# A change to a kernel

A Trainium2 kernel in raw Bass. Each change is traced through the code before it is run; then its result is given, and at the end why.

## The inputs

From the reference program:

~~~python
D_MODEL = 1024
BATCH = 1
SEQ = 256
DEPTH = 1
DEC_BATCH = 8
DEC_SEQ = 4
PAST_LEN = 2048
PAGE_SIZE = 128
ML_H = 4
ML_DK = 128
ML_DV = 128
ML_W = ML_H * ML_DV
MLSTM_CHUNK = 64
GD_H = 4
GD_DK = 128
GD_DV = 128
GD_W = GD_H * GD_DV
GD_CONV_CH = 2 * GD_H * GD_DK + GD_W
CONV_W = 4
GDN_CHUNK = 64
XA_H = 4
XA_DH = 128
XA_W = XA_H * XA_DH
MEM_LEN = 256
N_GROUPS = 4
EXPERTS_PER_GROUP = 4
N_EXPERTS = N_GROUPS * EXPERTS_PER_GROUP
TOP_K_IN_GROUP = 2
D_EXPERT = 512
EPS = 1e-6
IN_SIZES = (ML_H * ML_DK, ML_H * ML_DK, ML_W, ML_H, ML_H, ML_W,
            GD_CONV_CH, GD_H, GD_H, GD_W,
            XA_W,
            D_MODEL, D_MODEL, D_MODEL)
N_IN = sum(IN_SIZES)
kernel_name = 'hybrid_mlstm_gdn_memxattn_hmoe_step'
~~~

The reference program's inputs, by name, type and shape:

~~~text
x_prompt: float32 [1, 256, 1024]
x_sample: float32 [8, 4, 1024]
mem_prompt: float32 [1, 256, 1024]
cache_mem_k: float32 [1, 8, 256, 4, 128]
cache_mem_v: float32 [1, 8, 256, 4, 128]
state_mlstm_C: float32 [1, 8, 4, 128, 128]
state_mlstm_n: float32 [1, 8, 4, 128]
state_mlstm_m: float32 [1, 8, 4]
state_gdn_S: float32 [1, 8, 4, 128, 128]
state_gdn_conv: float32 [1, 8, 3, 1536]
norm_mix: float32 [1, 1024]
w_in: float32 [1, 1024, 7696]
b_igate: float32 [1, 4]
b_fgate: float32 [1, 4]
mlstm_norm: float32 [1, 512]
conv_w: float32 [1, 4, 1536]
a_log: float32 [1, 4]
dt_bias: float32 [1, 4]
gdn_norm: float32 [1, 128]
mem_norm: float32 [1, 1024]
w_mem_kv: float32 [1, 1024, 1024]
w_br_mlstm: float32 [1, 512, 1024]
w_br_gdn: float32 [1, 512, 1024]
w_br_xattn: float32 [1, 512, 1024]
w_out: float32 [1, 1024, 1024]
norm_ffn: float32 [1, 1024]
w_router_group: float32 [1, 1024, 4]
b_router_group: float32 [1, 4]
w_router_expert: float32 [1, 1024, 16]
b_router_expert: float32 [1, 16]
w_exp_gate: float32 [1, 16, 1024, 512]
w_exp_up: float32 [1, 16, 1024, 512]
w_exp_down: float32 [1, 16, 512, 1024]
final_norm: float32 [1024]
~~~

## The kernel

This version passes the check below. Parts that the changes do not touch are left out, as marked.

~~~python
from contextlib import ExitStack
import numpy as np
import concourse.bass as bass
from concourse import mybir
F32 = mybir.dt.float32
I32 = mybir.dt.int32
ALU = mybir.AluOpType
ACT = mybir.ActivationFunctionType
AX = mybir.AxisListType
D = 1024
KD = D // 128
SEQ, NB, DS = 256, 8, 4
NS = NB * DS
T = SEQ + NS
TILES = [(0, 128), (128, 128), (SEQ, NS)]
# ... lines 16 to 25 left out
G, EG = 4, 4
E = G * EG
SLOTS = 64
EPS = 1e-6
NEG = -1e30
RING, UNIT = 6, 4096
# ... lines 32 to 35 left out
PASSES = -(-T // SLOTS)
# ... lines 37 to 45 left out
C_ID, C_NEGP, C_NEGS, C_LVL = 0, 128, 256, 288
C_SEL = C_LVL + LEVELS * 128
C_BROW = C_SEL + H * 128
C_BCOL = C_BROW + NB * NS
C_IOTA = C_BCOL + NB
C_TRI = C_IOTA + SLOTS
C_FIRST = C_TRI + 128
C_N = C_FIRST + 3 * EG
C_RST = C_N
# ... lines 55 to 61 stand in the diff
    t[:, C_ID:C_ID + 128] = s == l
    t[:, C_NEGP:C_NEGP + 128] = np.where((s // L == l // L) & (s <= l), 0, NEG)
    t[:NS, C_NEGS:C_NEGS + NS] = np.where((s // DS == l // DS) & (s <= l), 0, NEG)[:NS, :NS]
# ... lines 65 to 78 left out
def bc(ap, *shape):
    return ap.to_broadcast(list(shape))
def build(nc, a, out):
    ctx = ExitStack()
    def sb(name, *shape):
        return ctx.enter_context(nc.sbuf_tensor(name, list(shape), F32))
    def sem(name):
        return ctx.enter_context(nc.semaphore(name))
    ring = sb("ring", 128, RING, UNIT)
    cst = sb("cst", 128, C_N)
# ... lines 89 to 94 left out
    PS = ctx.enter_context(nc.psum_tensor("PS", [128, 8, 512], F32))
    ident = cst[:, C_ID:C_ID + 128]
# ... lines 97 to 107 left out
    def place(start, *shape):
        n = int(np.prod(shape[1:]))
        assert start + n <= ARENA, (start, shape)
        v = arena[0:shape[0], start:start + n]
        if len(shape) == 3:
            v = v.rearrange("p (a b) -> p a b", b=shape[2])
        if len(shape) == 4:
            v = v.rearrange("p (a b c) -> p a b c", b=shape[2], c=shape[3])
        return v, start + n
# ... lines 117 to 133 left out
    rst = tiny(128, 3)
    negmax = tiny(128, H)
    psumx = tiny(128, H)
    COL_RS, COL_W, COL_IW, COL_EN, COL_G, COL_B, COL_EG, COL_KD = range(8)
    full = [sem(f"full{b}") for b in range(8)]
    free = [sem(f"free{b}") for b in range(8)]
# ... lines 140 to 150 left out
    def dstep(ins):
        steps["dve"] += 1
        ins.then_inc(dve_step, 1)
        nc.vector.wait_ge(dve_step, steps["dve"])
# ... lines 155 to 158 left out
    S = {}
    def sg(name):
        if name not in S:
            S[name] = sem(name)
        return S[name]
# ... lines 164 to 189 left out
    B0 = p
# ... lines 191 to 195 left out
    M0 = p
# ... lines 197 to 263 left out
    kds = cst[0:NS, C_SEL:C_SEL + W]
    vns = cst[0:NS, C_LVL + 256:C_LVL + 256 + W]
    Ss[0], q = spare(S0_, 128, NB, DH)
    Ss[1], q = spare(q, 128, NB, DH)
    Ss[2], q = spare(0, 128, NB, DH)
    Ss[3], q = spare(q, 128, NB, DH)
    vnb[1], q = spare(q, NS, NB, DH)
    x2, p = place(ARENA - 3 * D, 128, 3, D)
    sid = ctx.enter_context(nc.sbuf_tensor("sid", [128, 6], mybir.dt.uint32))
    xrows = nc.dram_tensor("moe_in", (E * SLOTS, D), F32, kind="Internal").ap()
    zrows = nc.dram_tensor("moe_out", (E * SLOTS, D), F32, kind="Internal").ap()
    hT_flat = hT[:, :, :].rearrange("p a b -> p (a b)")
    PAIR_STEP = B1
    h2p, p = place(B0, 128, 3, D)
    assert p <= PAIR_STEP
    x2T = hT[:, :, :]
    hg, p = place(M0, 128, KD, 4 * SLOTS)
    assert PAIR_STEP + UNIT <= M0 and p <= ARENA - 3 * D
# ... lines 282 to 288 stand in the diff
    actb = brT[0][:, :, :].rearrange("p a b -> p (a b)")[:, 512:1024].rearrange("p (a b) -> p a b", a=2)
    actT = [brT[0][:, :, :].rearrange("p a b -> p (a b)")[:, 256 * j:256 * j + 256] for j in range(2)]
# ... lines 291 to 305 stand in the diff
    rtmp = tiny(128, 3, 4)
    rt1 = tiny(128, 12, 3)
    msk = tiny(128, 3, E)
    not_in = tiny(128, 3, EG)[:, :, 0:2 * FIRST_PAIRS]
    first_rank = tiny(128, 3, EG)[:, :, 0:2 * FIRST_PAIRS]
    rkm = tiny(128, 3, E)
    le4 = tiny(128, 3, E)
# ... lines 313 to 339 left out
    for kind, j, n in (("br", 0, 0), ("gate", 0, 0), ("gate", 0, 1), ("gate", 2, 0), ("br", 2, 0), ("gate", 2, 1),
                       ("gate", 1, 0), ("gate", 1, 1), ("br", 1, 0)):
# ... lines 342 to 354 left out
    def unit(name):
        return ring[:, unit_no[name] % RING0, :]
    GROUP = [("xT", j, (5, 6, 7, 5)[j]) for j in range(4)] + [("gu", e, e % 2) for e in range(4)]
    GROUP += [("aT", e, 2) for e in range(4)] + [("dn", j, 3 + j % 2) for j in range(4)]
    g_uses, g_count = {}, [0] * 8
# ... lines 360 to 368 stand in the diff
                   for s_ in range(8)]
    def pair_no(kind, e, g):
        return 6 * g + G_PAIRS.index(("gu", e) if kind in "gu" else ("d", e // 2))
    def gslot(kind, e, g):
        return PAIR_SLOTS[pair_no(kind, e, g) % NPAIR] + ((kind == "u") if kind in "gu" else e % 2)
    def gunits(s_):
        if s_ < RING:
            return ring[:, s_:s_ + 2, :]
        return arena[:, 0:2 * PAIR_STEP].rearrange("p (a b) -> p a b", a=2)[:, :, 0:UNIT]
    def gunit(kind, e, g):
        s_ = gslot(kind, e, g)
        return ring[:, s_, :] if s_ < RING else arena[:, (s_ - RING) * PAIR_STEP:(s_ - RING) * PAIR_STEP + UNIT]
    def pair_rows(rows, pr_, g):
        r = SLOTS * (EG * g + 2 * pr_)
        return rows[r:r + 2 * SLOTS, :]
    def z_written(pr_, p, g):
        return sg(f"z_out{pr_}"), Z_SIGNALS[pr_] * p + 16 * g
    def gready(kind, e, p, g):
        s_ = gslot(kind, e, g)
        before = slot_before[s_] // RING0 + 1
# ... lines 389 to 395 stand in the diff
    def gtaken(kind, j, p, g):
        b, n = g_order(kind, j, p, g)
        return free[b], n
    def moved(kind, j, p, g):
        b, n = g_order(kind, j, p, g)
        return free[b], n + 1
    def gbank(kind, j):
        return PS[:, g_uses[(kind, j)][0], :]
    def gfull(kind, j):
        return full[g_uses[(kind, j)][0]]
    def gfree(kind, j):
        return free[g_uses[(kind, j)][0]]
# ... lines 408 to 413 left out
    def _(pe):
        def use(name, b):
            uses[name] = (b, count[b])
            if count[b]:
                pe.wait_ge(free[b], count[b])
# ... lines 419 to 434 left out
        pe.transpose(o[:, 0:NV], vrow, ident[0:NV, 0:NV]).then_inc(full[6], 1)
        pe.wait_ge(sg("xin4"), 16)
        turn_rows(4, (2, 3))
        def samples(o, src, chunks, w, done):
# ... lines 439 to 442 left out
            ins.then_inc(done, 1)
# ... lines 444 to 456 left out
        pe.wait_ge(*taken(("xT", 4, 1)))
# ... lines 458 to 485 left out
        pe.wait_ge(*taken(("xT", 2, 1)))
# ... lines 487 to 544 left out
        for t, (t0, n) in enumerate(TILES):
# ... lines 546 to 617 left out
        pe.transpose(o[0:NB * H + H, 0:128], nst, ident).then_inc(full[3], 1)
# ... lines 619 to 645 left out
        for t, (t0, n) in enumerate(TILES):
# ... lines 647 to 710 left out
        pe.transpose(o[:, 0:128], hcs, ident).then_inc(full[7], 1)
# ... lines 712 to 763 left out
        for t, (t0, n) in enumerate(TILES):
# ... lines 765 to 894 left out
        def turn_mixed(t, hf):
# ... lines 896 to 898 left out
            if t == 2:
                pe.transpose(o[:, 0:128], mixs[:, hf, :], ident).then_inc(full[hf], 1)
# ... lines 901 to 906 left out
        for nn in range(2):
# ... lines 908 to 934 left out
        def keep_busy(n):
            pe.wait_ge(free[3], count[3])
# ... lines 937 to 959 left out
        pe.wait_ge(sg("msk"), 1)
        pe.wait_ge(sg("ones"), 1)
        o = use("rank", 2)
        for t, (t0, n) in enumerate(TILES):
# ... lines 964 to 967 left out
        for u, (t0, n) in enumerate(TILES):
# ... lines 969 to 973 left out
        def pick_rows(pr_):
            pe.wait_ge(sg("h2p"), 3)
            pe.wait_ge(sg("pick"), pr_ + 1)
            for hf in range(2):
                pe.wait_ge(*gtaken("xT", 2 * pr_ + hf, 0, 0))
# ... lines 979 to 984 left out
                ins.then_inc(gfull("xT", 2 * pr_ + hf), 1)
        def turn_slots(pr_, p, g):
# ... lines 987 to 989 left out
            pe.wait_ge(*((sg(f"xg{pr_}"), 16 * (3 * p + g)) if g else
                         (sg(f"xf{pr_}"), 16 * (p + (pr_ >= FIRST_PAIRS)))))
            for hf in range(2):
                pe.wait_ge(*gtaken("xT", 2 * pr_ + hf, p, g))
                o = gbank("xT", 2 * pr_ + hf)
                for c in range(4):
                    ins = pe.transpose(o[:, 128 * c:128 * c + 128],
                                       xg[pr_][:, 512 * hf + 128 * c:512 * hf + 128 * c + 128], ident)
                ins.then_inc(gfull("xT", 2 * pr_ + hf), 1)
        def group(p, g):
            if g == 0:
                turn_slots(0, p, 0)
            for e in range(EG):
# ... lines 1003 to 1008 stand in the diff
                    turn_act(0, p, g)
                    turn_act(1, p, g)
                if e == 3 and g < G - 1:
                    turn_slots(1, p, g + 1)
# ... lines 1013 to 1019 stand in the diff
            pe.wait_ge(*gtaken("gu", e, p, g))
            o = gbank("gu", e)
            w = gunits(gslot("g", e, g))
            for k in range(KD):
                if e % 2 == 0 and k % 4 == 0:
                    pe.wait_ge(*moved("xT", e + k // 4, p, g))
# ... lines 1026 to 1030 left out
        def turn_act(e, p, g):
            pe.wait_ge(sg("act"), (4 * p + g) * 4 + (e + 1))
            pe.wait_ge(*gtaken("aT", e, p, g))
            o = gbank("aT", e)
# ... lines 1035 to 1044 stand in the diff
                    for x in range(2):
                        pe.wait_ge(*gready("d", 2 * pr_ + x, p, g))
                pe.wait_ge(*gtaken("dn", 2 * pr_ + nn, p, g))
                o = gbank("dn", 2 * pr_ + nn)
                for c in range(4):
                    hf, cc = c // 2, c % 2
                    for x in range(2):
                        w = gunit("d", 2 * pr_ + x, g)[:, D * c + 512 * nn:D * c + 512 * nn + 512]
                        ins = pe.matmul(o[64 * x:64 * x + 64, :],
                                        actT[2 * pr_ + x][:, 128 * cc + 64 * hf:128 * cc + 64 * hf + 64], w,
                                        start=(c == 0), stop=(c == 3))
                ins.then_inc(gfull("dn", 2 * pr_ + nn), 1)
# ... lines 1057 to 1065 left out
    def _(sp):
# ... lines 1067 to 1069 left out
        sp.dma_start(ident, a["table"][:, C_ID:C_ID + 128]).then_inc(sg("id_in"), 16)
        for j in (3, 4):
            sp.dma_start(xin[:, j, :], a["mem_prompt"][0, 128 * (j - 3):128 * (j - 2), :]).then_inc(sg(f"xin{j}"), 16)
        r = 0
        for x, n in ((a["norm_mix"][0], KD), (a["mem_norm"][0], KD), (a["mlstm_norm"][0], H),
                     (a["gdn_norm"][0], 1), (a["norm_ffn"][0], KD)):
            sp.dma_start(vrow[r:r + n, :], x.rearrange("(r c) -> r c", c=128)).then_inc(sg("vrow_in"), 16)
# ... lines 1077 to 1082 left out
        for j, (t0, n) in enumerate(TILES):
            x = a["x_prompt"][0, t0:t0 + n, :] if j < 2 else a["x_sample"].rearrange("b s d -> (b s) d")
            sp.dma_start(xin[0:n, j, :], x).then_inc(sg(f"xin{j}"), 16)
        load_unit(1, *units[1])
        sp.dma_start(cst[:, C_NEGP:C_N], a["table"][:, C_NEGP:C_N]).then_inc(sg("cst_in"), 16)
# ... lines 1088 to 1092 left out
        def last_reader(q, p):
            g, j = divmod(q, 6)
            kind, e = G_PAIRS[j]
            return gfilled("gu", e, p, g) if kind == "gu" else gfilled("dn", 2 * e + 1, p, g)
        def load_pair(q, p):
            first = isinstance(p, int)
            g, j = divmod(q, 6)
            kind, e = G_PAIRS[j]
            s_ = PAIR_SLOTS[q % NPAIR]
            if q >= NPAIR:
                sp.wait_ge(*last_reader(q - NPAIR, p))
            elif not first:
                sp.wait_ge(*last_reader(q - NPAIR + 6 * G, p - 1))
            elif s_ == 4:
                sp.wait_ge(sg("Ss_out"), 16 * H)
            elif s_ == 6:
                sp.wait_ge(*filled(("hbT", 2)))
                sp.wait_ge(sg("kv_out"), 32)
            else:
                for x in (s_, s_ + 1):
                    sp.wait_ge(*filled(unit_last[units[slot_before[x]][0]]))
            for kd_, ex in ((("g", e), ("u", e)) if kind == "gu" else (("d", 2 * e), ("d", 2 * e + 1))):
# ... lines 1115 to 1120 left out
                if q == 6 * G - 1:
                    sp.dma_start(dst[:, :, 0:512], src[:, :, 0:512]).then_inc(sg("d_half"), 16)
                else:
                    sp.dma_start(dst, src).then_inc(ring_full[gslot(kd_, ex, g)], 16)
            if q == NPAIR - 1:
                sp.wait_ge(sg("x_out"), 96 * (p + 1))
                for pr_ in range(FIRST_PAIRS if first else 0, 2):
                    sp.dma_start(xg[pr_], pair_rows(xrows, pr_, 0)).then_inc(sg(f"xf{pr_}"), 16)
            if q == 6 * G - 1:
                for ex in (2, 3):
                    src = a["w_exp_down"][0, EG * g + ex].rearrange("(c p) n -> p c n", p=128)
                    dst = gunit("d", ex, g).rearrange("p (c n) -> p c n", c=4)
                    sp.dma_start(dst[:, :, 512:1024], src[:, :, 512:1024]) \
                        .then_inc(ring_full[gslot("d", ex, g)], 16)
# ... lines 1135 to 1144 stand in the diff
            if n >= RING0:
                sp.wait_ge(*filled(unit_last[units[n - RING0][0]]))
            load_unit(n, name, src)
            if unit_no["gout"] <= n < unit_no["gout"] + 2:
                r = 512 * (n - unit_no["gout"])
                sp.dma_start(xrows[r:r + 512, :].rearrange("(p c) n -> p c n", p=128), bc(zrow, 128, 4, D)) \
                    .then_inc(sg("zeroed"), 16)
        load_pairs(0)
        sp.wait_ge(sg("flag"), 1)
# ... lines 1154 to 1166 stand in the diff
        small_in = sg("small_in")
        for dst, src in ((bias4[:, 0:1], a["b_igate"][0]), (bias4[:, 1:2], a["b_fgate"][0]),
                         (bias4[:, 2:3], a["dt_bias"][0]), (bias4[:, 3:4], a["a_log"][0])):
            pool.dma_start(dst, src.rearrange("(n a) -> n a", a=1)).then_inc(small_in, 16)
        pool.dma_start(brb[:, 0:G], a["b_router_group"][0].partition_broadcast(128)).then_inc(small_in, 16)
        pool.dma_start(brb[:, G:20], a["b_router_expert"][0].partition_broadcast(128)).then_inc(small_in, 16)
        pool.dma_start(rset, a["table"][0:H, C_RST:C_RST + T]).then_inc(small_in, 16)
# ... lines 1174 to 1241 left out
        for t, (t0, n) in enumerate(TILES):
            x = a["x_prompt"][0, t0:t0 + n, :] if t < 2 else a["x_sample"].rearrange("b s d -> (b s) d")
            pool.dma_start(x2[0:n, t, :], x).then_inc(sg("x2_in"), 16)
# ... lines 1245 to 1247 left out
        pool.dma_start(gfin, a["final_norm"].partition_broadcast(128)).then_inc(sg("gfin_in"), 16)
        ticks = [0]
        def waited(p):
            if not isinstance(p, int):
                pool.wait_ge(sg("tick"), POOL_TICKS * (p - 1) + (ticks[0] + 1))
                pool.tensor_tensor(tick, ident[0:1, 0:1], ident[0:1, 0:1], ALU.mult).then_inc(sg("tick"), 1)
                ticks[0] += 1
        def scatter_rows():
            for t, (t0, n) in enumerate(TILES):
                for k in range(2):
# ... lines 1258 to 1271 stand in the diff
        def slots_group(p, g):
            if g == 0:
                pool.wait_ge(sg("x_out"), 96 * (p + 1))
                for pr_ in range(2):
                    pool.wait_ge(*gfilled("xT", 2 * pr_ + 1, p, 0))
                    read_slots(pr_, p, 1)
            for pr_ in range(2):
# ... lines 1279 to 1296 stand in the diff
        pool.wait_ge(sg("sid"), 1)
        scatter_rows()
        for g in range(G):
            slots_group(0, g)
        pool.wait_ge(sg("flag"), 1)
# ... lines 1302 to 1315 stand in the diff
    @block.scalar
    def _(act):
        def run(o, i, f, **kw):
            return act.activation(o, i, f, **kw)
        act.preload_act_table_set("natural_log_exp_and_others")
# ... lines 1321 to 1330 left out
        def copy_out(name, o, i, scale=1.0, wait=True):
            if wait:
                act.wait_ge(*filled(name))
            run(o, i, ACT.Copy, scale=scale).then_inc(freed(name), 1)
        def rows_out(name, t, o, scale, f=ACT.Copy, done=None):
# ... lines 1336 to 1338 left out
            else:
                for c in range(4):
                    ins = run(o[0:NS, t, 128 * c:128 * c + 128], bank_of((name, t))[NS * c:NS * c + NS, 0:128], f,
                              scale=scale)
            ins.then_inc(done or freed((name, t)), 1)
        for name, o in (("kvK", memk), ("kvV", memv)):
            for m in range(2):
                act.wait_ge(*filled((name, m)))
                act.mul(o[:, m, :], bank_of((name, m)), rstd[:, 3 + m:4 + m]).then_inc(freed((name, m)), 1)
# ... lines 1348 to 1352 left out
        run(ROW_B, bank_of("gates")[96:100, 0:T], ACT.Exp, scale=-1.0).then_inc(sg("rowB"), 1)
        act.wait_ge(sg("rowZ"), 1)
        astep(run(ROW_E, ROW_E, ACT.Exp))
        run(ROW_E, ROW_E, ACT.Ln, bias=1.0).then_inc(sg("rowL"), 1)
        for t, (t0, n) in enumerate(TILES):
            rows_out("q", t, q_t, 1.0)
        for t, (t0, n) in enumerate(TILES):
            rows_out("k", t, k_t, QSCALE)
        act.wait_ge(sg("rowX"), 1)
        run(STK_EN, ROW_M, ACT.Exp, scale=-1.0)
# ... lines 1363 to 1365 left out
        run(STK_KD, ROW_KD, ACT.Exp).then_inc(sg("rows"), 1)
        act.preload_act_table_set("exp_and_others")
        for t, (t0, n) in enumerate(TILES):
# ... lines 1369 to 1378 left out
        for t, (t0, n) in enumerate(TILES):
# ... lines 1380 to 1388 left out
            for h in range(H):
                ins = run(dx[0:n, h * n:(h + 1) * n], bank_of(("dl", t))[0:n, h * n:(h + 1) * n], ACT.Exp,
                          bias=cols[0:n, t, COL_RS, h:h + 1])
# ... lines 1392 to 1412 left out
            run(hs4[0:n, 4, :], hs4[0:n, 3, :], ACT.Exp, scale=-0.5).then_inc(sg("ms_r"), 1)
        act.wait_ge(*filled(("haT", 2)))
        run(rowG, ROW_G, ACT.Copy).then_inc(sg("rowG"), 1)
        copy_out("nT", nrow, bank_of("nT")[0:NB * H + H, 0:128])
        act.preload_act_table_set("exp_and_others")
        def gate_out(t):
# ... lines 1419 to 1422 left out
            run(gtmp[:, 0:wd], bank_of(("gout", t))[:, 0:wd], ACT.Tanh, scale=0.5).then_inc(sg("gout_e"), 1)
# ... lines 1424 to 1429 left out
        for t, (t0, n) in enumerate(TILES):
# ... lines 1431 to 1436 left out
        for t, (t0, n) in enumerate(TILES):
# ... lines 1438 to 1446 left out
        for i in range(2):
# ... lines 1448 to 1450 left out
            for h in range(H):
                name = ("xs", i, h // 2)
                ins = run(pr[:, h, :], bank_of(name)[:, MEM * (h % 2):MEM * (h % 2) + MEM], ACT.Exp,
                          bias=negmax[:, h:h + 1], accum_out=psumx[:, h:h + 1])
# ... lines 1455 to 1490 left out
        for t, (t0, n) in enumerate(TILES):
# ... lines 1492 to 1499 left out
            run(hs4[0:n, 2:4, :], hs4[0:n, 0:2, :], ACT.Exp, scale=-0.5).then_inc(sg("gss_r"), 1)
# ... lines 1501 to 1506 left out
            for h in range(H):
                ins = run(dG[0:n, h * n:(h + 1) * n], bank_of(("dG", t))[0:n, h * n:(h + 1) * n], ACT.Exp,
                          bias=cols[0:n, t, COL_G, h:h + 1])
# ... lines 1510 to 1537 left out
            run(hs4[0:n, 7, :], hs4[0:n, 6, :], ACT.Exp, scale=-0.5).then_inc(sg("gs_r"), 1)
# ... lines 1539 to 1541 left out
        for nn in range(2):
# ... lines 1543 to 1547 left out
        def rms_x2(t, n, where):
            astep(run(where[0:n, :], x2[0:n, t, :], ACT.Square, accum_out=rst[0:n, t:t + 1]))
            astep(run(rst[0:n, t:t + 1], rst[0:n, t:t + 1], ACT.Ln, scale=1.0 / D, bias=EPS))
            run(rst[0:n, t:t + 1], rst[0:n, t:t + 1], ACT.Exp, scale=-0.5).then_inc(sg("rst"), 1)
        act.preload_act_table_set("natural_log_exp_and_others")
        for i, t in enumerate((0, 2, 1)):
# ... lines 1554 to 1557 left out
            act.wait_ge(sg("rst"), i + 1)
            act.mul(h2p[0:n, t, :].rearrange("p (c f) -> p f c", c=KD), x2[0:n, t, :].rearrange("p (f c) -> p f c", c=KD),
                    rst[0:n, t:t + 1]).then_inc(sg("h2p"), 1)
        act.wait_ge(sg("lge"), 1)
        run(rtmp, rtmp, ACT.Exp).then_inc(sg("lge_r"), 1)
        act.wait_ge(sg("top"), 1)
        run(rt1[:, 5, :], rt1[:, 4, :], ACT.Exp).then_inc(sg("top_r"), 1)
        act.preload_act_table_set("exp_and_others")
        def group(p, g):
            it = 4 * p + g
            def half_sigmoid(e):
                act.wait_ge(*gfilled("gu", e, p, g))
                act.wait_ge(sg("ea_free"), it * 4 + (e + 1))
                run(ea[:, e % 2, :], gbank("gu", e)[:, 0:256], ACT.Tanh, scale=0.5).then_inc(sg("ea"), 1)
            def act_out(e):
                act.wait_ge(*gfilled("aT", e, p, g))
                if g or not isinstance(p, int):
                    act.wait_ge(*gfilled("dn", 2 * (e // 2) + 1, p, g - 1))
# ... lines 1576 to 1605 stand in the diff
        cp = dve.tensor_copy
        marks = [0]
        def mark(sem_, n=1):
            marks[0] = (marks[0] + 1) % NSCRAP
            dve.memset(scrap[:, marks[0]:marks[0] + 1], 0.0).then_inc(sem_, n)
        dve.wait_ge(*filled("vec"))
        cp(vecT, bank_of("vec")[:, 0:NV]).then_inc(freed("vec"), 1)
        dve.wait_ge(*taken("vec"))
        for j in (3, 4, 0, 1, 2):
            n = NS if j == 2 else 128
            if j == 0:
                for i, (_, m) in enumerate(TILES):
                    dve.wait_ge(sg("rstd"), i + 1)
                    ts(xin[0:m, i, :], xin[0:m, i, :], rstd[0:m, i:i + 1], None, ALU.mult).then_inc(sg("x_norm"), 1)
            for hf in range(2):
# ... lines 1621 to 1623 left out
                dve.wait_ge(*filled(("xT", j, hf)))
                tt(dst, bank_of(("xT", j, hf))[:, 0:4 * n].rearrange("p (c l) -> p c l", c=4),
                   bc(vecT[:, g0:g0 + 4].unsqueeze(2), 128, 4, n), ALU.mult).then_inc(freed(("xT", j, hf)), 1)
# ... lines 1627 to 1635 left out
        stt(ROW_E, ROW_Z, -1.0, ROW_Z, ALU.mult, ALU.min).then_inc(sg("rowZ"), 1)
# ... lines 1637 to 1670 left out
        for t, (t0, n) in enumerate(TILES):
# ... lines 1672 to 1687 left out
        for t, (t0, n) in enumerate(TILES):
# ... lines 1689 to 1697 left out
        for t, (t0, n) in enumerate(TILES):
# ... lines 1699 to 1704 left out
        for t, (t0, n) in enumerate(TILES):
# ... lines 1706 to 1730 left out
        for t, (t0, n) in enumerate(TILES):
# ... lines 1732 to 1739 left out
            cp(qwx[:, 0:H * n], bank_of(("qwT", t))[:, 0:H * n]).then_inc(freed(("qwT", t)), 1)
# ... lines 1741 to 1756 left out
            if t < 2:
# ... lines 1758 to 1763 left out
                if t == 1:
                    cp(nst[:, NB * H:], Cp[:, :, DH]).then_inc(sg("Cp"), 1)
            else:
# ... lines 1767 to 1780 left out
                for h in range(H):
# ... lines 1782 to 1790 left out
                    cp(nst[:, h:NB * H:H], Cs[:, h, :, DH]).then_inc(sg("Cs"), 1)
# ... lines 1792 to 1819 left out
            tt(brT[0][:, :, t0:t0 + n], bank_of(("haT", t))[:, 0:H * n].rearrange("p (h l) -> p h l", h=H),
               bc(vecT[:, V_ML:V_ML + H].unsqueeze(2), 128, H, n), ALU.mult).then_inc(freed(("haT", t)), 1)
# ... lines 1822 to 1861 left out
        for i in range(2):
# ... lines 1863 to 1870 left out
            tt(pr, pr, bc(psumx.unsqueeze(2), 128, H, MEM), ALU.mult).then_inc(sg("pr"), 1)
# ... lines 1872 to 1875 left out
            cp(prT[:, 1, :], bank_of(("prT", i, 1))).then_inc(freed(("prT", i, 1)), 1)
# ... lines 1877 to 1887 left out
        ts(pr[:, 0, :], pr[:, 0, :], psumx[:, 0:1], None, ALU.mult).then_inc(sg("pr"), 1)
# ... lines 1889 to 1901 left out
        def merge_out(j, nn, t):
# ... lines 1903 to 1909 left out
            stt(dst, s, 1.0, o, ALU.add, ALU.mult).then_inc(freed(("mb", j, nn, t)), 1)
# ... lines 1911 to 1926 left out
        def masked_values(h):
            if h >= 2:
                dve.wait_ge(*filled(("So2", h - 2, 1)))
            tt(vnb[h % 2], bc(vns[:, 128 * h:128 * h + 128].unsqueeze(1), NS, NB, DH),
               bc(cst[0:NS, C_BCOL:C_BCOL + NB].unsqueeze(2), NS, NB, DH), ALU.mult).then_inc(sg("vnb"), 1)
# ... lines 1932 to 1942 left out
        for t, (t0, n) in enumerate(TILES):
# ... lines 1944 to 1971 left out
            cp(kbT[:, 0:H * n], bank_of(("kbT", t))[:, 0:H * n]).then_inc(freed(("kbT", t)), 1)
            dve.wait_ge(*filled(("qdT", t)))
            cp(qdT[:, 0:H * n], bank_of(("qdT", t))[:, 0:H * n]).then_inc(freed(("qdT", t)), 1)
# ... lines 1975 to 2060 left out
        for nn in range(2):
# ... lines 2062 to 2073 left out
        def add_out(t, nn):
            name = (("out", nn), t)
            dve.wait_ge(*filled(name))
            if t < 2:
                xx = x2[:, t, 512 * nn:512 * nn + 512]
                ins = tt(xx, xx, bank_of(name), ALU.add)
            else:
                for c in range(4):
                    xx = x2[0:NS, t, 512 * nn + 128 * c:512 * nn + 128 * c + 128]
# ... lines 2083 to 2091 left out
        for t, nn in OUT_ORDER[0:4]:
# ... lines 2093 to 2102 left out
        dve.wait_ge(sg("rst"), 3)
        dve.wait_ge(*filled("lg"))
        for t, (t0, n) in enumerate(TILES):
# ... lines 2106 to 2109 left out
        first = cst[:, C_FIRST:C_FIRST + 3 * EG]
# ... lines 2111 to 2118 left out
        tt(rtmp, LG[:, :, 0:G], w4(rt1[:, 0, :]), ALU.subtract).then_inc(sg("lge"), 1)
# ... lines 2120 to 2128 left out
        tt(rt1[:, 4, :], rt1[:, 2, :], rt1[:, 1, :], ALU.subtract).then_inc(sg("top"), 1)
        dstep(tt(oh2, oh1, oh3, ALU.add))
        tt(by_group(msk), bc(oh2.unsqueeze(2), 128, 3, G, EG), chosen, ALU.mult).then_inc(sg("msk"), 1)
# ... lines 2132 to 2139 left out
        def slot_ids(p, step):
# ... lines 2141 to 2145 left out
            tt(sid[:, :], sidf, past, ALU.add).then_inc(sg("sid"), 1)
        def pass_weights(step):
            for k in range(2):
                ins = ts(w_in_pass.rearrange("p (t k) -> p k t", k=2)[:, k, :],
                         past.rearrange("p (t k) -> p k t", k=2)[:, k, :], 0.0, None, ALU.is_equal)
            step(ins)
            for k in range(2):
# ... lines 2153 to 2158 stand in the diff
        for t, (t0, n) in enumerate(TILES):
            ins = tt(first_rank[0:n, t, :], bank_of("rank")[0:n, E * t:E * t + 2 * FIRST_PAIRS], not_in[0:n, t, :], ALU.add)
        dstep(ins)
        for pr_ in range(FIRST_PAIRS):
            tt(pick[pr_].rearrange("p t (e j) -> p t e j", e=2),
               bc(cst[:, C_IOTA:C_IOTA + SLOTS].unsqueeze(1).unsqueeze(1), 128, 3, 2, SLOTS),
               bc(first_rank[:, :, 2 * pr_:2 * pr_ + 2].unsqueeze(3), 128, 3, 2, SLOTS), ALU.is_equal) \
                .then_inc(sg("pick"), 1)
        for t, (t0, n) in enumerate(TILES):
# ... lines 2168 to 2173 left out
        cp(flag[0:1, 0:1], rt1[0:1, 11, 0:1]).then_inc(sg("flag"), 1)
        mark(freed("rank"), 1)
        dve.wait_ge(sg("lge_r"), 1)
        dstep(dve.tensor_reduce(rt1[:, 3, :], rtmp, AX.X, ALU.add))
        dstep(dve.reciprocal(rt1[:, 3, :], rt1[:, 3, :]))
        dve.wait_ge(sg("top_r"), 1)
        dstep(ts(rt1[:, 6, :], rt1[:, 5, :], 1.0, None, ALU.add))
        dstep(dve.reciprocal(rt1[:, 6, :], rt1[:, 6, :]))
        dstep(tt(rt1[:, 6, :], rt1[:, 6, :], rt1[:, 3, :], ALU.mult))
# ... lines 2183 to 2208 stand in the diff
                stt(ee, ee, 1.0, gbank("gu", e)[:, 0:256], ALU.add, ALU.mult).then_inc(sg("silu"), 1)
                dve.wait_ge(sg("silu"), it * 4 + (e + 1))
                if e >= 2:
                    dve.wait_ge(*gfilled("aT", e - 2, p, g))
                stt(ab, ee, 0.5, gbank("gu", e)[:, 256:512], ALU.mult, ALU.mult).then_inc(sg("act"), 1)
                dve.wait_ge(sg("act"), it * 4 + (e + 1))
                mark(gfree("gu", e), 1)
                mark(sg("ea_free"), 1)
                if e == 0 and g == 0:
# ... lines 2218 to 2230 stand in the diff
            with dve.Fori(1, PASSES) as p:
                done = [0]
                def pass_step(ins):
# ... lines 2234 to 2260 stand in the diff
         ("C_p", (1, 1, H, DH, DH)), ("n_p", (1, 1, H, DH)), ("m_p", (1, 1, H)), ("S_p", (1, 1, H, DH, DH)),
         ("conv_p", (1, 1, HIST, CCH)),
         ("C_s", (1, NB, H, DH, DH)), ("n_s", (1, NB, H, DH)), ("m_s", (1, NB, H)), ("S_s", (1, NB, H, DH, DH)),
# ... lines 2264 to 2280 left out
~~~

## The check

Each version is built for the chip and then run in the instruction-level simulator with its race detector on. The run must end, and the outputs must be finite and agree with the reference within bounds. A version can fail by a data race, a semaphore race, a deadlock, NaN or inf, wrong values, a read of memory that it has not written, or a refusal by the build. The simulator fills memory that was never written with NaN and refuses most reads of bytes that still belong to an earlier tile. The race detector takes semaphore waits and drains, with what follows from them, as order. Queue order serves between TensorE's matmuls and transposes, except in the row-tile case below; on another engine it does not order a compute instruction's write after an earlier compute instruction's read, whatever the distance. It also counts as data races, when nothing orders them, two engines on one PSUM bank and 32-partition quadrant, reads included; two matmuls from different row tiles of one tiling mode into one bank and quadrant; and two Pool instructions in which different Q7 cores both read or both write the same 16 partitions, the cores being counted from each operand's start partition. A wait on an engine's compute instruction covers its earlier compute instructions. Most reads of SBUF or PSUM bytes last written under another tensor's name are refused, padding included.

## Change 1, to the kernel above

~~~diff
--- before.py
+++ after.py
@@ -55,7 +55,7 @@
 C_Z = C_RST + T
 C_ALL = C_Z + D
 NONE = 4096.0
-PASS_STEPS, POOL_TICKS = 13, 15
+PASS_STEPS, POOL_TICKS = 15, 16
 def constants():
     t = np.zeros((128, C_ALL), np.float32)
     s, l = np.arange(128)[:, None], np.arange(128)[None, :]
@@ -282,7 +282,13 @@
     xg0, p = place(UNIT, 128, D)
     assert p <= B0
     xg = [xg0, hT_flat[:, 0:D]]
-    gat = ring[:, 0:2, :].rearrange("p a b -> p (a b)")[:, 0:6 * D].rearrange("p (t k n) -> p t k n", t=3, k=2)
+    turned_w = [place(UNIT + D + T * j, 128, T)[0] for j in range(2)]
+    assert UNIT + D + 2 * T <= B0
+    last_w = [hT_flat[:, 2 * D:2 * D + EG * SLOTS], place(B0 + 3 * D, 128, EG * SLOTS)[0],
+              place(PAIR_STEP + UNIT, NS, EG * SLOTS)[0]]
+    assert B0 + 3 * D + EG * SLOTS <= PAIR_STEP and PAIR_STEP + UNIT + EG * SLOTS <= M0
+    yrows = ring[:, 4:6, :].rearrange("p a b -> p (a b)")[:, 0:3 * D].rearrange("p (t n) -> p t n", t=3)
+    scaled = [xg[0][:, 0:512], xg[0][:, 512:1024], xg[1][:, 0:512]]
     gfin = cst[:, C_LVL + 512:C_LVL + 512 + D]
     assert C_LVL + 512 + D <= C_BCOL
     outp = [hT_flat[:, D:2 * D], brT[2][:, :, :].rearrange("p a b -> p (a b)")[:, 0:D]]
@@ -291,15 +297,19 @@
     actT += [cst[:, C_LVL + 256 * j:C_LVL + 256 * j + 256] for j in range(2)]
     OUT_ORDER = ((0, 0), (0, 1), (2, 0), (2, 1), (1, 0), (1, 1))
     LAST_ORDER = (2, 0, 1)
+    act_junk = actb.rearrange("p a b -> p (a b)")
     route = brT[1][:, :, :].rearrange("p a b -> p (a b)")
     sel = route[:, 0:6 * E].rearrange("p (t k e) -> p t k e", t=3, k=2)
     prod = route[:, 6 * E:12 * E].rearrange("p (t k e) -> p t k e", t=3, k=2)
-    slot0, rank2, past, sidf, w_in_pass = (route[:, 12 * E + 8 * j:12 * E + 8 * j + 6] for j in range(5))
+    slot0, rank2, past, sidf, w_in_pass, w_low = (route[:, 12 * E + 8 * j:12 * E + 8 * j + 6] for j in range(6))
     ea = route[:, 256:768].rearrange("p (a b) -> p a b", a=2)
     FIRST_PAIRS = 2
     pick = [route[:, 768:768 + 6 * SLOTS].rearrange("p (t n) -> p t n", t=3),
             place(UNIT + D, 128, 3, 2 * SLOTS)[0]][0:FIRST_PAIRS]
     LG = tiny(128, 3, 20)
+    half_ss, half_bias, half_ss2 = (LG[:, :, j] for j in range(3))
+    last_cmb = LG[:, :, 4:8]
+    last_rank = LG[:, :, 8:12]
     oh = tiny(128, 3, 4)
     oh1 = tiny(128, 3, 4)
     oh2 = tiny(128, 3, 4)
@@ -360,9 +370,15 @@
     for kind, j, b in GROUP:
         g_uses[(kind, j)] = (b, g_count[b])
         g_count[b] += 1
+    LAST = [("pT", 0, 5), ("pT", 1, 6), (("y", 0), 0, 7), (("y", 0), 1, 5), (("y", 0), 2, 6),
+            (("y", 1), 0, 0), (("y", 1), 1, 1), (("y", 1), 2, 2)]
+    l_uses, l_count = {}, [0] * 8
+    for kind, j, b in LAST:
+        l_uses[(kind, j)] = (b, l_count[b])
+        l_count[b] += 1
     g_base = [0] * 8
     G_PAIRS = [("gu", 0), ("gu", 1), ("gu", 2), ("gu", 3), ("d", 0), ("d", 1)]
-    Z_SIGNALS = (16 * G, 16 * (G - 1))
+    Z_SIGNALS = (16 * (G - 1), 16 * (G - 1))
     PAIR_SLOTS = [6, 4, 2, 0]
     NPAIR = len(PAIR_SLOTS)
     slot_before = [max((n for n in range(NU) if n % RING0 == s_), default=-1) if s_ < RING0 else -1
@@ -389,7 +405,25 @@
         return ring_full[s_], p * (16 * 6 * G // NPAIR) + 16 * (before + pair_no(kind, e, g) // NPAIR + 1)
     def g_order(kind, j, p, g):
         b, n = g_uses[(kind, j)]
-        return b, (4 * p + g) * g_count[b] + (g_base[b] + n)
+        return b, p * (4 * g_count[b] + l_count[b]) + (g * g_count[b] + g_base[b] + n)
+    def l_order(kind, j, p):
+        b, n = l_uses[(kind, j)]
+        return b, p * (4 * g_count[b] + l_count[b]) + (4 * g_count[b] + g_base[b] + n)
+    def lfilled(kind, j, p):
+        b, n = l_order(kind, j, p)
+        return full[b], n + 1
+    def ltaken(kind, j, p):
+        b, n = l_order(kind, j, p)
+        return free[b], n
+    def lmoved(kind, j, p):
+        b, n = l_order(kind, j, p)
+        return free[b], n + 1
+    def lbank(kind, j):
+        return PS[:, l_uses[(kind, j)][0], :]
+    def lfull(kind, j):
+        return full[l_uses[(kind, j)][0]]
+    def lfree(kind, j):
+        return free[l_uses[(kind, j)][0]]
     def gfilled(kind, j, p, g):
         b, n = g_order(kind, j, p, g)
         return full[b], n + 1
@@ -1003,6 +1037,8 @@
                 gate_up(e, p, g)
                 if e == 1 and g == 0:
                     turn_slots(1, p, 0)
+                if e == 0 and g == G - 1:
+                    turn_weights(p)
                 if e == 1 and g < G - 1:
                     turn_slots(0, p, g + 1)
                 if e == 2:
@@ -1013,7 +1049,35 @@
             turn_act(2, p, g)
             down(0, p, g)
             turn_act(3, p, g)
-            down(1, p, g)
+            if g < G - 1:
+                down(1, p, g)
+                return
+            for nn in range(2):
+                to_tokens(0, nn, p)
+            for nn in range(2):
+                down(1, p, g, (nn,))
+                to_tokens(1, nn, p)
+        def turn_weights(p):
+            pe.wait_ge(sg("last_w"), p + 1)
+            for pr_ in range(2):
+                pe.wait_ge(*ltaken("pT", pr_, p))
+                o = lbank("pT", pr_)
+                for t, (t0, n) in enumerate(TILES):
+                    ins = pe.transpose(o[:, t0:t0 + n], last_w[t][0:n, 128 * pr_:128 * pr_ + 128], ident[0:n, 0:n])
+                ins.then_inc(lfull("pT", pr_), 1)
+        def to_tokens(pr_, nn, p):
+            pe.wait_ge(*lmoved("pT", pr_, p))
+            pe.wait_ge(*moved("dn", 2 * pr_ + nn, p, G - 1))
+            if (pr_, nn) == (1, 1):
+                pe.wait_ge(sg("dn_half"), p + 1)
+            for t in LAST_ORDER:
+                t0, n = TILES[t]
+                if pr_ == 0:
+                    pe.wait_ge(*ltaken(("y", nn), t, p))
+                ins = pe.matmul(lbank(("y", nn), t)[0:n, :], turned_w[pr_][:, t0:t0 + n],
+                                outp[pr_][:, 512 * nn:512 * nn + 512], start=(pr_ == 0), stop=(pr_ == 1))
+                if pr_:
+                    ins.then_inc(lfull(("y", nn), t), 1)
         def gate_up(e, p, g):
             pe.wait_ge(*gready("g", e, p, g))
             pe.wait_ge(*gready("u", e, p, g))
@@ -1035,10 +1099,10 @@
             for c in range(2):
                 ins = pe.transpose(o[:, 128 * c:128 * c + 128], actb[:, e % 2, 128 * c:128 * c + 128], ident)
             ins.then_inc(gfull("aT", e), 1)
-        def down(pr_, p, g):
+        def down(pr_, p, g, halves=(0, 1)):
             for e in (2 * pr_, 2 * pr_ + 1):
                 pe.wait_ge(*moved("aT", e, p, g))
-            for nn in range(2):
+            for nn in halves:
                 if (g, pr_, nn) == (G - 1, 1, 0):
                     pe.wait_ge(sg("d_half"), 32 * (p + 1))
                 else:
@@ -1135,10 +1199,6 @@
         def load_pairs(p):
             for q in range(1 if isinstance(p, int) else 0, 6 * G):
                 load_pair(q, p)
-            for nn in range(2):
-                sp.wait_ge(*moved("dn", 2 + nn, p, G - 1))
-                sp.dma_start(pair_rows(zrows, 1, G - 1)[:, 512 * nn:512 * nn + 512],
-                             outp[1][:, 512 * nn:512 * nn + 512]).then_inc(sg("z_last"), 16)
         for n, (name, src) in enumerate(units[2:], 2):
             if n == NU - 1:
                 load_pair(0, 0)
@@ -1154,13 +1214,17 @@
         most = sp.value_load(flag[0:1, 0:1], min_val=0, max_val=T)
         with sp.If(most > SLOTS):
             with sp.Fori(1, PASSES) as p:
-                sp.wait_ge(sg("added"), p)
+                sp.wait_ge(sg("y"), 3 * p)
+                sp.wait_ge(sg("y_first"), 3 * p)
                 load_pairs(p)
+                sp.wait_ge(sg("y"), 3 * p + 3)
+                sp.wait_ge(sg("y_first"), 3 * p + 3)
         for i, t in enumerate(LAST_ORDER):
             t0, n = TILES[t]
             y = out["y_prompt"][0, t0:t0 + n, :] if t < 2 else out["y_sample"].rearrange("b s d -> (b s) d")
             sp.wait_ge(sg("y"), i + 1)
-            sp.dma_start(y, x2[0:n, t, :]).then_inc(sg("y_out"), 16)
+            sp.wait_ge(sg("y_first"), i + 1)
+            sp.dma_start(y, yrows[0:n, t, :]).then_inc(sg("y_out"), 16)
         sp.wait_ge(sg("y_out"), 48)
     @block.gpsimd
     def _(pool):
@@ -1258,14 +1322,19 @@
                     pool.indirect_dma_start(xrows, bass.IndirectOffsetOnAxis(sid[0:n, 2 * t + k:2 * t + k + 1], 0),
                                             h2p[0:n, t, :], None, bounds_check=E * SLOTS - 1, oob_is_err=False) \
                         .then_inc(sg("x_out"), 16)
-        def gather_rows(signal):
-            for t in LAST_ORDER:
+        def gather_rows(p):
+            for pr_ in range(2):
+                pool.wait_ge(*gfilled("xT", 2 * pr_ + 1, p, G - 1))
+            for i, t in enumerate(LAST_ORDER):
                 n = TILES[t][1]
+                if i or not isinstance(p, int):
+                    pool.wait_ge(sg("rows_added"), 3 * p + i)
+                waited(p)
                 for k in range(2):
-                    pool.indirect_dma_start(gat[0:n, t, k, :], None, zrows,
+                    pool.indirect_dma_start(xg[k][0:n, :], None, zrows,
                                             bass.IndirectOffsetOnAxis(sid[0:n, 2 * t + k:2 * t + k + 1], 0),
-                                            bounds_check=E * SLOTS - 1, oob_is_err=False) \
-                        .then_inc(sg(f"{signal}{t}"), 16)
+                                            bounds_check=(E - EG) * SLOTS - 1, oob_is_err=False) \
+                        .then_inc(sg("rows_in"), 16)
         def read_slots(pr_, p, g):
             waited(p)
             pool.dma_start(xg[pr_], pair_rows(xrows, pr_, g)).then_inc(sg(f"xg{pr_}"), 16)
@@ -1279,18 +1348,16 @@
                 if g + 2 < G:
                     pool.wait_ge(*gfilled("xT", 2 * pr_ + 1, p, g + 1))
                     read_slots(pr_, p, g + 2)
+            if g == G - 1:
+                for pr_ in range(2):
+                    pool.wait_ge(sg(f"z_out{pr_}"), Z_SIGNALS[pr_] * (p + 1))
+                gather_rows(p)
+                return
             for pr_ in range(2):
-                if (g, pr_) == (G - 1, 1):
-                    continue
                 for nn in range(2):
                     pool.wait_ge(*moved("dn", 2 * pr_ + nn, p, g))
                 waited(p)
                 pool.dma_start(pair_rows(zrows, pr_, g), outp[pr_]).then_inc(sg(f"z_out{pr_}"), 16)
-            if g == G - 1:
-                for pr_ in range(2):
-                    pool.wait_ge(sg(f"z_out{pr_}"), Z_SIGNALS[pr_] * (p + 1))
-                pool.wait_ge(sg("z_last"), 32 * (p + 1))
-                waited(p)
         pool.memset(tick, 0.0).then_inc(sg("tick"), 1)
         pool.wait_ge(sg("zeroed"), 32)
         pool.wait_ge(sg("h2p"), 3)
@@ -1302,14 +1369,12 @@
         most = pool.value_load(flag[0:1, 0:1], min_val=0, max_val=T)
         with pool.If(most > SLOTS):
             with pool.Fori(1, PASSES) as p:
-                gather_rows("gat")
                 pool.wait_ge(sg("sid"), p + 1)
                 waited(p)
                 scatter_rows()
                 for g in range(G):
                     slots_group(p, g)
                 assert ticks[0] == POOL_TICKS
-        gather_rows("last")
         for s, n in (("Ss_out", 16 * H), ("kv_out", 32), ("memk_out", 32), ("m_out", 32), ("n_out", 32), ("tail_out", 32),
                      ("gfin_in", 16), ("wr_in", 32)):
             pool.wait_ge(sg(s), n)
@@ -1576,30 +1641,66 @@
                 run(actT[e], gbank("aT", e)[:, 0:256], ACT.Copy).then_inc(gfree("aT", e), 1)
             def down_out(pr_):
                 act.wait_ge(*gfilled("dn", 2 * pr_, p, g))
-                if g or not isinstance(p, int):
+                if g:
                     act.wait_ge(*z_written(pr_, p, g))
+                elif not isinstance(p, int):
+                    act.wait_ge(*lfilled(("y", 0), LAST_ORDER[-1], p - 1))
                 run(outp[pr_][:, 0:512], gbank("dn", 2 * pr_), ACT.Copy).then_inc(gfree("dn", 2 * pr_), 1)
+            def weights_out(pr_):
+                act.wait_ge(*lfilled("pT", pr_, p))
+                run(turned_w[pr_], lbank("pT", pr_)[:, 0:T], ACT.Copy).then_inc(lfree("pT", pr_), 1)
+            def norm(i, t):
+                n = TILES[t][1]
+                act.wait_ge(*lmoved(("y", 1), t, p))
+                run(act_junk[0:n, :], x2[0:n, t, 512:1024], ACT.Square, accum_out=half_ss2[0:n, t:t + 1]) \
+                    .then_inc(sg("norm_step"), 1)
+                act.wait_ge(sg("norm_step"), 6 * p + (2 * i + 1))
+                act.wait_ge(sg("half_bias"), p + 1)
+                run(rst[0:n, t:t + 1], half_ss2[0:n, t:t + 1], ACT.Ln, scale=1.0 / D, bias=half_bias[0:n, t:t + 1]) \
+                    .then_inc(sg("norm_step"), 1)
+                act.wait_ge(sg("norm_step"), 6 * p + (2 * i + 2))
+                run(rst[0:n, t:t + 1], rst[0:n, t:t + 1], ACT.Exp, scale=-0.5).then_inc(sg("last_rst"), 1)
+            def first_out(t, done):
+                n = TILES[t][1]
+                act.wait_ge(sg("last_rst"), 3 * p + done)
+                act.wait_ge(sg("scaled"), 3 * p + done)
+                act.mul(yrows[0:n, t, 0:512], scaled[t][0:n, :], rst[0:n, t:t + 1]).then_inc(sg("y_first"), 1)
             for e in range(3):
                 half_sigmoid(e)
+                if e == 0 and g == G - 1:
+                    weights_out(0)
+                    weights_out(1)
             act_out(0)
             act_out(1)
             half_sigmoid(3)
+            if g == G - 1:
+                act.preload_act_table_set("natural_log_exp_and_others")
             act_out(2)
             down_out(0)
             act_out(3)
             down_out(1)
+            if g == G - 1:
+                for t in LAST_ORDER:
+                    n = TILES[t][1]
+                    act.wait_ge(*lmoved(("y", 0), t, p))
+                    ins = run(act_junk[0:n, :], x2[0:n, t, 0:512], ACT.Square, accum_out=half_ss[0:n, t:t + 1])
+                    ins.then_inc(sg("half_ss"), 1)
+                act.wait_ge(*gfilled("dn", 3, p, g))
+                run(outp[1][:, 512:768], gbank("dn", 3)[:, 0:256], ACT.Copy).then_inc(sg("dn_half"), 1)
+                for i, t in enumerate(LAST_ORDER):
+                    norm(i, t)
+                    if i:
+                        first_out(LAST_ORDER[i - 1], i)
+                first_out(LAST_ORDER[2], 3)
         for g in range(G):
             group(0, g)
         act.wait_ge(sg("flag"), 1)
         most = act.value_load(flag[0:1, 0:1], min_val=0, max_val=T)
         with act.If(most > SLOTS):
             with act.Fori(1, PASSES) as p:
+                act.preload_act_table_set("exp_and_others")
                 for g in range(G):
                     group(p, g)
-        act.preload_act_table_set("natural_log_exp_and_others")
-        for i, t in enumerate(LAST_ORDER):
-            act.wait_ge(sg("x3"), i + 1)
-            rms_x2(t, TILES[t][1], xg[0])
     @block.vector
     def _(dve):
         tt, ts, stt = dve.tensor_tensor, dve.tensor_scalar, dve.scalar_tensor_tensor
@@ -2153,6 +2254,7 @@
                 ins = tt(w_in_pass.rearrange("p (t k) -> p k t", k=2)[:, k, :],
                          w_in_pass.rearrange("p (t k) -> p k t", k=2)[:, k, :], rt1[:, 6 + k, :], ALU.mult)
             step(ins)
+            step(stt(w_low, slot0, float((E - EG) * SLOTS), w_in_pass, ALU.is_lt, ALU.mult))
         dstep(dve.memset(first_rank, 0.0))
         dstep(ts(not_in, msk[:, :, 0:2 * FIRST_PAIRS], 0.0, NONE, ALU.is_equal, ALU.mult))
         dve.wait_ge(*filled("rank"))
@@ -2183,26 +2285,52 @@
         dstep(tt(rt1[:, 7, :], rt1[:, 6, :], rt1[:, 5, :], ALU.mult))
         pass_weights(dstep)
         mark(sg("ea_free"), 2)
-        def add_rows(t, signal, p, step):
+        def last_choices():
+            by_choice = rt1[:, 6:8, :].rearrange("p k t -> p t k")
+            last_sel = sel[:, :, :, E - EG:E]
+            lp = prod[:, :, :, 0:EG]
+            dstep(tt(lp, last_sel, bc(by_choice.unsqueeze(3), 128, 3, 2, EG), ALU.mult))
+            dstep(tt(last_cmb, lp[:, :, 0, :], lp[:, :, 1, :], ALU.add))
+            dstep(ts(last_rank, msk[:, :, E - EG:E], 0.0, NONE, ALU.is_equal, ALU.mult))
+            dstep(tt(last_rank, last_rank, rkm[:, :, E - EG:E], ALU.add))
+        def last_weights():
+            for t, (t0, n) in enumerate(TILES):
+                for e in range(EG):
+                    ins = ts(last_w[t][0:n, SLOTS * e:SLOTS * e + SLOTS], cst[0:n, C_IOTA:C_IOTA + SLOTS],
+                             last_rank[0:n, t, e:e + 1], last_cmb[0:n, t, e:e + 1], ALU.is_equal, ALU.mult)
+            ins.then_inc(sg("last_w"), 1)
+        def add_rows(i, p, step):
+            t = LAST_ORDER[i]
             n = TILES[t][1]
-            dve.wait_ge(sg(f"{signal}{t}"), 32 * p)
+            dve.wait_ge(sg("rows_in"), 96 * p + 32 * (i + 1))
             xx = x2[0:n, t, :]
-            step(stt(xx, gat[0:n, t, 0, :], w_in_pass[0:n, 2 * t:2 * t + 1], xx, ALU.mult, ALU.add))
-            ins = stt(xx, gat[0:n, t, 1, :], w_in_pass[0:n, 2 * t + 1:2 * t + 2], xx, ALU.mult, ALU.add)
-            if signal == "last":
-                ins.then_inc(sg("x3"), 1)
-            else:
-                step(ins)
+            for k in range(2):
+                step(stt(xx, xg[k][0:n, :], w_low[0:n, 2 * t + k:2 * t + k + 1], xx, ALU.mult, ALU.add))
+            mark(sg("rows_added"), 1)
+        def add_tokens(t, nn, p):
+            n = TILES[t][1]
+            xx = x2[0:n, t, 512 * nn:512 * nn + 512]
+            dve.wait_ge(*lfilled(("y", nn), t, p))
+            tt(xx, xx, lbank(("y", nn), t)[0:n, :], ALU.add).then_inc(lfree(("y", nn), t), 1)
+        def scale_first(t, p):
+            n = TILES[t][1]
+            dve.wait_ge(*lmoved(("y", 0), t, p))
+            tt(scaled[t][0:n, :], x2[0:n, t, 0:512], gfin[0:n, 0:512], ALU.mult).then_inc(sg("scaled"), 1)
         def slots_out(pr_, p, g):
             for hf in range(2):
                 j = 2 * pr_ + hf
                 dve.wait_ge(*gfilled("xT", j, p, g))
                 tt(hg[:, 4 * hf:4 * hf + 4, 128 * pr_:128 * pr_ + 128], gbank("xT", j).rearrange("p (c l) -> p c l", c=4),
                    bc(gffn[:, 4 * hf:4 * hf + 4].unsqueeze(2), 128, 4, 128), ALU.mult).then_inc(gfree("xT", j), 1)
-        def group(p, g):
+        def group(p, g, step):
             it = 4 * p + g
             if g == 0:
                 slots_out(0, p, 0)
+            if g == 1:
+                if isinstance(p, int):
+                    last_choices()
+                    dve.wait_ge(sg("gfin_in"), 16)
+                last_weights()
             for e in range(EG):
                 ee, ab = ea[:, e % 2, :], actb[:, e % 2, :]
                 dve.wait_ge(sg("ea"), it * 4 + (e + 1))
@@ -2218,13 +2346,32 @@
                     slots_out(1, p, 0)
                 if e % 2 and g < G - 1:
                     slots_out(e // 2, p, g + 1)
+                if e and g == G - 1:
+                    add_rows(e - 1, p, step)
             for pr_ in range(2):
+                if (g, pr_) == (G - 1, 1):
+                    for t in LAST_ORDER:
+                        add_tokens(t, 0, p)
+                    scale_first(LAST_ORDER[0], p)
                 dve.wait_ge(*gfilled("dn", 2 * pr_ + 1, p, g))
-                if g or not isinstance(p, int):
+                if g:
                     dve.wait_ge(*z_written(pr_, p, g))
-                cp(outp[pr_][:, 512:1024], gbank("dn", 2 * pr_ + 1)).then_inc(gfree("dn", 2 * pr_ + 1), 1)
+                c0 = 256 if (g, pr_) == (G - 1, 1) else 0
+                cp(outp[pr_][:, 512 + c0:1024], gbank("dn", 2 * pr_ + 1)[:, c0:512]).then_inc(gfree("dn", 2 * pr_ + 1), 1)
+            if g == G - 1:
+                for t in LAST_ORDER[1:]:
+                    scale_first(t, p)
+                dve.wait_ge(sg("half_ss"), 3 * p + 3)
+                ts(half_bias, half_ss, 1.0 / D, EPS, ALU.mult, ALU.add).then_inc(sg("half_bias"), 1)
+                for t in LAST_ORDER:
+                    add_tokens(t, 1, p)
+                for i, t in enumerate(LAST_ORDER):
+                    n = TILES[t][1]
+                    dve.wait_ge(sg("last_rst"), 3 * p + (i + 1))
+                    stt(yrows[0:n, t, 512:1024], x2[0:n, t, 512:1024], rst[0:n, t:t + 1], gfin[0:n, 512:1024],
+                        ALU.mult, ALU.mult).then_inc(sg("y"), 1)
         for g in range(G):
-            group(0, g)
+            group(0, g, dstep)
         dve.wait_ge(sg("flag"), 1)
         most = dve.value_load(flag[0:1, 0:1], min_val=0, max_val=T)
         with dve.If(most > SLOTS):
@@ -2234,27 +2381,13 @@
                     done[0] += 1
                     ins.then_inc(sg("pass_step"), 1)
                     dve.wait_ge(sg("pass_step"), PASS_STEPS * (p - 1) + done[0])
-                for t in LAST_ORDER:
-                    add_rows(t, "gat", p, pass_step)
-                mark(sg("added"), 1)
                 pass_step(ts(rank2, rank2, -float(SLOTS), None, ALU.add))
+                pass_step(ts(last_rank, last_rank, -float(SLOTS), None, ALU.add))
                 slot_ids(p, pass_step)
                 pass_weights(pass_step)
+                for g in range(G):
+                    group(p, g, pass_step)
                 assert done[0] == PASS_STEPS
-                for g in range(G):
-                    group(p, g)
-        def final_norm(t):
-            n = TILES[t][1]
-            dve.wait_ge(sg("rst"), 4 + LAST_ORDER.index(t))
-            stt(x2[0:n, t, :], x2[0:n, t, :], rst[0:n, t:t + 1], gfin[0:n, :], ALU.mult, ALU.mult) \
-                .then_inc(sg("y"), 1)
-        add_rows(2, "last", 1, dstep)
-        add_rows(0, "last", 1, dstep)
-        dve.wait_ge(sg("gfin_in"), 16)
-        final_norm(2)
-        add_rows(1, "last", 1, dstep)
-        final_norm(0)
-        final_norm(1)
     ctx.close()
 _OUTS = [("y_prompt", (1, SEQ, D)), ("y_sample", (NB, DS, D)),
          ("mem_k", (1, 1, MEM, H, DH)), ("mem_v", (1, 1, MEM, H, DH)),
~~~

### Trace

1. The diff, hunk by hunk.
- Constants: `PASS_STEPS` 13 to 15, `POOL_TICKS` 15 to 16.
- Buffers: `gat` goes. `turned_w`, `last_w`, `yrows` (ring slot 4) and `scaled` (over `xg`) come.
- Tiny views: `act_junk` over `actb`, `w_low` in `route`, `half_ss`, `half_bias`, `half_ss2`, `last_cmb`, `last_rank` in `LG`.
- Banks: `LAST` puts pT in 5, 6, (y,0) in 7, 5, 6 and (y,1) in 0, 1, 2. `Z_SIGNALS` becomes 48, 48. `g_order` and `l_order` count both lists.
- PE: `turn_weights`, `to_tokens`, `down(..., halves)`.
- SP: `z_last` writes go; waits on `y` and `y_first` come; output comes from `yrows`.
- Pool: gathers into `xg`, three per pass, bound 767, semaphores `rows_in`, `rows_added`.
- ACT: `weights_out`, `norm`, `first_out`, half sums, and a copy of part of dn 3 with `dn_half`.
- DVE: `last_choices`, `last_weights`, `add_rows`, `add_tokens`, `scale_first`, and dn 3 copied from column 256 in the last group.

2. Do the two constants agree? The old 13 steps were 6 for adding rows, 1 for `rank2`, 2 in `pass_weights`, which leaves 4 for `slot_ids`. Now there are 2 for the ranks, 4, 3 with `w_low`, and 6 in `add_rows`: 15. Pool ticks are 1 before the scatter, 6 in `read_slots`, 6 z writes for g 0..2, and 3 gathers: 16. Both asserts hold.

3. Spaces. `hT_flat` has 8*288 = 2304 columns, and `last_w[0]` ends at 2048+256 = 2304. `w_low` sits at 192+40 = 232..238, below `ea` at 256. `yrows` is 3072 columns of slot 4's 4096. The other places have asserts. `turned_w` covers `pick[1]`, but its ACT write waits `lfilled("pT", ...)`, a PE instruction later than `pick_rows`.

4. Bank counts. Bank 5 has xT 0 and xT 3 per group, then pT 0 and (y,0),1. The g=3 transposes are issued during g=2, so pT really comes fifth after 4*2 uses: index 8, then 9; pass 1 starts at 10, as `p * (4*2+2)` says. Bank 6 gives 4, 5, and 7 gives 4. Banks 0, 1, 2 take (y,1) after the last gu and aT. Each last use gets one full and one free increment: the y matmuls signal only for `pr_` 1, and `add_tokens` frees once. The six y banks are distinct, so no `start` clears another open group's bits.

5. Can the tail of g=3 deadlock? PE issues `to_tokens(0,0)`, `to_tokens(0,1)`, `down(1,(0,))`, `to_tokens(1,0)`, `down(1,(1,))`, `to_tokens(1,1)`. The fourth needs dn 2 moved, by ACT's `down_out(1)`. That completes (y,0), which DVE adds before it waits on dn 3. ACT's half sums need these adds, then `dn_half` needs dn 3. PE has issued dn 3 by then. `to_tokens(1,1)` gets both signals and (y,1) completes. `half_bias` follows `half_ss` at 3. No cycle appears. Pool's gather waits on z writes of g≤2 and on xT of g=3, all earlier.

6. Are gathers safe in `xg`? Pool waits for both halves' g=3 transposes. Tile i waits `rows_added` at 3p+i, so the earlier sum has read the buffer. Out-of-range rows keep finite x rows and meet `w_low` of 0. `rows_in` targets 32, 64, 96 match two gathers each. `scaled` is written only after 96. The next pass's SP load waits `y` and `y_first` at 3p, which covers ACT's reads of `scaled` and the `yrows` writes.

7. `outp` reuse. In g=3 both copies wait z_out 48p+48. In the next pass's g=0, ACT waits on (y,0) of tile 1, which is after both first-half matmuls. DVE has already waited on (y,1). These close.

8. Who reads dn 3's bank in the last group? `("dn", j, 3 + j % 2)` gives j=3 bank 4. DVE, at (g, pr_) = (3, 1), runs:
`dve.wait_ge(*gfilled("dn", 2 * pr_ + 1, p, g))`
`cp(outp[pr_][:, 512 + c0:1024], gbank("dn", 2 * pr_ + 1)[:, c0:512])`, with c0 = 256. ACT runs:
`act.wait_ge(*gfilled("dn", 3, p, g))`
`run(outp[1][:, 512:768], gbank("dn", 3)[:, 0:256], ACT.Copy)`.
Both read all 128 partitions of bank 4, at disjoint columns. Is there an order between them?

9. Candidates for an edge from DVE's copy to ACT's: ACT's previous waits are `lmoved(("y", 0), t, p)` for tiles 2, 0, 1. Those increments come from `add_tokens(t, 0, p)`, issued before `cp` on DVE. `scale_first(LAST_ORDER[0])` signals `scaled`, which ACT waits on only later. Nothing ACT waits on comes from the copy. For the reverse edge, DVE before `cp` waits for dn 3 full and z_out; DVE waits `half_ss` at 3p+3 only after `cp`, and that signal precedes ACT's dn 3 read anyway. `dn_half` is awaited by PE alone. Both are released by the same `full[4]` increment and nothing orders them.

10. Disjoint columns do not help. The Trainium skill's "PSUM — Partial Sum Buffer" says two engines on one bank and quadrant collide, a ScalarE read with a VectorE read included, whatever columns are touched. The check counts such reads too. This is in pass 0, outside any `If`, so it is always reached.

11. Another place: the three `act_junk` squares write the same bytes with no wait on ACT's own increments between them. The stated check does not say plainly whether queue order serves for write after write there. It would be the same class of fault. `rkm` and `slot0` are computed in lines left out, so their exact contents stay open.

12. Weighing: counts, gathers, bank rotation and buffer reuse close. The unordered ACT and DVE reads of bank 4 in the last group stay open on every schedule, because no semaphore links them either way. The forecast is a data race reported as a PSUM bank conflict, ahead of any value comparison.

Verdict before the run: it fails with a data race (chance of passing: 6 in 100).

### Result

The version failed with a data race.

~~~text
RaceCondition: Single-core race (core 0)
WRITE(brT0) without proper synchronization with prior op WRITE(brT0) which is Activation instruction #305, but this WRITE is only synchronized with Activation instructions through #304.
Prior Instruction I-5584 : ACT Activation wait:S[free6]>=31 out=[dt.float32@brT0_set+512:[[1152, 32], [1, 512]], dt.float32@small_set+1099:[[1620, 32], [20, 1]]] in=[dt.float32@arena_set+18032:[[19056, 32], [1, 512]], 0, 1, 0] func=ActivationFunctionType.Square  update:S[half_ss]++1
Current Instruction I-5586 : ACT Activation wait:S[free7]>=41 out=[dt.float32@brT0_set+512:[[1152, 128], [1, 512]], dt.float32@small_set+1059:[[1620, 128], [20, 1]]] in=[dt.float32@arena_set+15984:[[19056, 128], [1, 512]], 0, 1, 0] func=ActivationFunctionType.Square  update:S[half_ss]++1
~~~

## Trying a fix

Step 11 found it: instructions #305 (I-5584, tile 2) and I-5586 (tile 0) are successive half-sum squares writing `act_junk`, at brT0+512; I-5586 is synchronized only through #304. Each needs its predecessor's completion. The patch also orders bank 4's two readers, steps 8 to 10.

~~~diff
--- before.py
+++ after.py
@@ -1681,10 +1681,11 @@
             down_out(1)
             if g == G - 1:
-                for t in LAST_ORDER:
+                for i, t in enumerate(LAST_ORDER):
                     n = TILES[t][1]
                     act.wait_ge(*lmoved(("y", 0), t, p))
                     ins = run(act_junk[0:n, :], x2[0:n, t, 0:512], ACT.Square, accum_out=half_ss[0:n, t:t + 1])
                     ins.then_inc(sg("half_ss"), 1)
-                act.wait_ge(*gfilled("dn", 3, p, g))
+                    act.wait_ge(sg("half_ss"), 3 * p + (i + 1))
+                act.wait_ge(*moved("dn", 3, p, g))
                 run(outp[1][:, 512:768], gbank("dn", 3)[:, 0:256], ACT.Copy).then_inc(sg("dn_half"), 1)
                 for i, t in enumerate(LAST_ORDER):
~~~

Each square now completes before the next writes `act_junk`; the third wait also covers the first square in `norm`, whose later ones follow `norm_step`. ACT reads bank 4 only after DVE's copy increments `free[4]`, and that copy does not need `dn_half`, so no cycle appears. No increment or space is added. Left-out lines, notably `rkm` and `slot0`, and later passes could still hide a fault, but the printed orderings close. Chance of passing: 66 in 100.

The patched version passed the check.

The pass confirms the pair of edits together; the patched version was not run on a chip, and the bank 4 wait was not tested alone. The patch cures the overlap with real order and gives up overlap between the two dn 3 copies. Its third `half_ss` wait is redundant: DVE waits for all three squares before `add_tokens(t, 1, p)`, and `norm` waits for those adds.

## Why change 1 failed

The check and the message decide: outside TensorE a same-engine overwrite needs a wait or a drain, or what follows from them, as its order. The second square waits only for DVE's `add_tokens(0, 0, p)`, which does not wait for the first square. Before the change, `rms_x2` wrapped each Square in `astep`, which likely waits (its body is left out).

On a chip this pair looks harmless (not run): no code reads the squares, and the accumulators go to separate columns. Only the checker objects to it.

The trace in hindsight. The forecast of a data race was right, but the reported cause is not the one that decided it: steps 8 to 10 rest on bank 4. Step 11 named the reported lines and left them open; the result settles that.

Step 11's doubt had some ground: the check takes waits and drains as order and grants queue order between TensorE instructions, but for another engine it spells out only a write after an earlier read. The message shows that a write after a write is treated the same way.

Step 12 is false in "reported as a PSUM bank conflict": the message names `brT0`. It is also false in "buffer reuse close": the reuse of `act_junk` is the reported fault.

Step 1 is false in "three per pass": there are three tiles with two gathers each, so six gathers are issued. Step 4 is false in "comes fifth after 4*2 uses": index 8 is the ninth use. Step 6's "keep finite x rows" is sure for the first tile gathered alone; later ones may keep an earlier tile's gathered rows.

The bank 4 reads are unordered in the failing version and a chip hazard by the PSUM page; no run reported them. The `slot_ids` count of 4 in step 2 came by subtraction from the old `PASS_STEPS`, since part of `slot_ids` is left out.

To carry over. When several instructions of one engine other than TensorE write the same bytes, even a throwaway output, check that a wait or a drain covers the previous write, or give each its own bytes: a wait on another engine's increment helps only if that increment is itself ordered after the earlier write.
